# A change to a kernel

A Trainium2 kernel in raw Bass. Each change is traced through the code before it is run; then its result is given, and at the end why.

## The inputs

From the reference program:

~~~python
D_MODEL = 2048
BATCH = 1
SEQ = 256
DEPTH = 1
D_MIX = D_MODEL
D_CONF = D_MIX // 2
D_SC = D_MIX - D_CONF
CONF_KERNEL = 31
SC_KERNEL = 3
D_IN_PROJ = 2 * D_CONF + 3 * D_SC
PEER_HEADS = 8
N_KEYS = 128
N_EXPERTS = N_KEYS * N_KEYS
D_KEY = 256
D_HALF = D_KEY // 2
TOPK_HALF = 16
TOPK = 16
TOKEN_BLOCK = 128
LN_EPS = 1e-5
DEEPNORM_ALPHA = (2.0 * DEPTH) ** 0.25
DEEPNORM_BETA = (8.0 * DEPTH) ** -0.25
kernel_name = 'hybrid_conformer_shortconv_peer_layer'
_drawn_inputs = setup_inputs
def setup_inputs(seed: int = 0) -> dict:
    key = jax.random.key(seed)
    ks = jax.random.split(key, 20)
    f32 = jnp.float32
    L = DEPTH
    def nrm(k, shape, scale):
        return jax.random.normal(k, shape, f32) * scale
    return {
        'x': jax.random.normal(ks[0], (BATCH, SEQ, D_MODEL), f32),
        'w_in': nrm(ks[1], (L, D_MODEL, D_IN_PROJ), D_MODEL ** -0.5),
        'b_in': nrm(ks[2], (L, D_IN_PROJ), 0.02),
        'conf_conv_w': nrm(ks[3], (L, CONF_KERNEL, D_CONF), CONF_KERNEL ** -0.5),
        'conf_conv_b': nrm(ks[4], (L, D_CONF), 0.02),
        'conf_ln_g': 1.0 + nrm(ks[5], (L, D_CONF), 0.02),
        'conf_ln_b': nrm(ks[6], (L, D_CONF), 0.02),
        'sc_conv_w': nrm(ks[7], (L, SC_KERNEL, D_SC), SC_KERNEL ** -0.5),
        'sc_conv_b': nrm(ks[8], (L, D_SC), 0.02),
        'w_out': nrm(ks[9], (L, D_MIX, D_MODEL), D_MIX ** -0.5 * DEEPNORM_BETA),
        'b_out': nrm(ks[10], (L, D_MODEL), 0.02),
        'ln1_g': 1.0 + nrm(ks[11], (L, D_MODEL), 0.02),
        'ln1_b': nrm(ks[12], (L, D_MODEL), 0.02),
        'w_q': nrm(ks[13], (L, D_MODEL, PEER_HEADS * D_KEY), D_MODEL ** -0.5),
        'sub_keys': nrm(ks[14], (L, PEER_HEADS, 2, N_KEYS, D_HALF), D_HALF ** -0.5),
        'peer_u': nrm(ks[15], (L, N_EXPERTS, D_MODEL), D_MODEL ** -0.5),
        'peer_v': nrm(ks[16], (L, N_EXPERTS, D_MODEL), DEEPNORM_BETA),
        'ln2_g': 1.0 + nrm(ks[17], (L, D_MODEL), 0.02),
        'ln2_b': nrm(ks[18], (L, D_MODEL), 0.02),
    }
def setup_inputs(seed=0):
    import zlib
    import numpy as np
    out = dict(_drawn_inputs(seed))
    spreads = {}
    factors = {'conf_ln_g': 2.901, 'conf_ln_b': 3.508, 'sc_conv_b': 2.734, 'ln2_g': 2.826, 'ln2_b': 2.842}
    for name, (base, spread) in spreads.items():
        noise = np.random.default_rng([zlib.crc32(name.encode()), seed]).standard_normal(out[name].shape)
        drawn = base * np.exp(spread * noise) if base else spread * noise
        out[name] = __import__('jax').numpy.asarray(drawn.astype(out[name].dtype))
    for name, factor in factors.items():
        out[name] = (out[name] * factor).astype(out[name].dtype)
    return out
~~~

## The kernel

This version passes the check below. Parts that the changes do not touch are left out, as marked.

~~~python
import concourse.bass as bass
from concourse import mybir
from contextlib import ExitStack
P = 128
T = 256
TB = T // P
D = 2048
KT = D // P
HALF = KT // 2
CONF_TILES = 8
SC_TILES = 8
TAPS = 31
SC_TAPS = 3
HEADS = 8
TOPK = 16
N_KEYS = 128
DCH = 512
NCH = D // DCH
GROUP = 4
GROUPS = N_KEYS // GROUP
QUARTER = 32
GROUPS_Q = QUARTER // GROUP
BATCH = 8
PARTS = 2
LOWER = 2.0 ** 11
EXPONENT = 0x7F800000
FRACTION = 0x007FFFFF
ONE = 0x3F800000
ALPHA = 2.0 ** 0.25
EPS = 1e-5
RAW = 4
SPLIT = 4
LEAD = 3
HLEAD = LEAD + 1
AHEAD = 6
UP_FIRST = 8
UP_LOOPS = 8
U_CONF = 0
U_SC = U_CONF + 2 * 2 * CONF_TILES
U_OUT = U_SC + 3 * 2 * SC_TILES
U_Q = U_OUT + NCH * HALF
U_PRE = U_Q + 2 * 2 * HEADS
U_MAIN = U_PRE + AHEAD * GROUP * 2
STEP = 4
GSTEP = GROUP * STEP
U_TAIL = U_MAIN + (GROUPS - AHEAD) * GSTEP
U_END = U_TAIL + AHEAD * 2 * GROUP
X1_ORDER = [(0, 0), (0, 1), (0, 2), (1, 0), (1, 1), (0, 3), (1, 2), (1, 3)]
X1_HALF = 5
LN2_VECTOR = [(0, 0), (0, 1), (1, 0), (1, 1), (1, 2)]
LN2_POOL = [(0, 3), (0, 2), (1, 3)]
PC_B = 0
PC_CW = PC_B + 2 * CONF_TILES + 3 * SC_TILES
PC_CB = PC_CW + CONF_TILES * TAPS
PC_LG = PC_CB + CONF_TILES
PC_LB = PC_LG + CONF_TILES
PC_SW = PC_LB + CONF_TILES
PC_SB = PC_SW + SC_TILES * SC_TAPS
PC_END = PC_SB + SC_TILES
def build(nc, x_t, x_nat, w_in, w_out, w_q, u_w, v_w, params, sub_keys, b_out, ln1_g, ln1_b, ln2_g, ln2_b, out):
    f32 = mybir.dt.float32
    f32r = mybir.dt.float32r
    bf16 = mybir.dt.bfloat16
    f16 = mybir.dt.float16
    u32 = mybir.dt.uint32
    ALU = mybir.AluOpType
    ACT = mybir.ActivationFunctionType
    AX = mybir.AxisListType
    ds = bass.ds
    ctx = ExitStack()
    with ctx:
        def sb(name, shape, dt, where=ctx):
            return where.enter_context(nc.sbuf_tensor(name, shape, dt))
        def sem(name):
            return ctx.enter_context(nc.semaphore(name))
        raw = sb("raw", [P, RAW, HALF * P], f32)
        w_hi = [sb(f"w_hi{i}", [P, HALF * P], f32r) for i in range(SPLIT)]
        w_lo = [sb(f"w_lo{i}", [P, HALF * P], f32r) for i in range(SPLIT)]
        xt_hi = sb("xt_hi", [P, KT, T], f32r)
        xt_lo = sb("xt_lo", [P, KT, T], f32r)
        acc = sb("acc", [P, TB, D], f32)
        iota = sb("iota", [P, P], f32)
        iota_t = sb("iota_t", [P, P, BATCH], f16)
        ident = sb("ident", [P, P], f32)
        stats = sb("stats", [P, TB, NCH, 6], f32)
        mv = sb("mv", [P, TB, 2], f32)
        rstd = sb("rstd", [P, TB, 1], f32)
        neg_mean = sb("neg_mean", [P, TB, 1], f32)
        early = ExitStack()
# ... lines 90 to 143 left out
        bank = [ctx.enter_context(nc.psum_tensor(f"bank{i}", [P, DCH], f32)) for i in range(8)]
        y_banks = [[bank[6], bank[7]], [bank[4], bank[5]], [bank[1], bank[3]], [bank[0], bank[2]]]
        def x1_bank(b, d):
            return bank[d if b else NCH + d]
        USED0, GLU0, S0, TAPS0, SC0, GATES0 = 1, 2, 2, 1, 1, 2
        raw_in = [sem(f"raw_in{i}") for i in range(RAW)]
        hi_done = sem("hi_done")
        lo_done = [sem(f"lo_done{i}") for i in range(SPLIT)]
        used = sem("used")
        xt_in = [sem(f"xt_in{i}") for i in range(4)]
# ... lines 154 to 191 left out
        s_ready = sem("s_ready")
        rt = sem("rt")
        rt_exp_in = sem("rt_exp_in")
        rt_exp = sem("rt_exp")
        sel_done = sem("sel_done")
        sel_tr = sem("sel_tr")
        tabs_copied = sem("tabs_copied")
        tabs_done = sem("tabs_done")
        gelu_done = sem("gelu_done")
        oh_first = sem("oh_first")
        oh_chain = sem("oh_chain")
        oh1_first = sem("oh1_first")
        oh_done = sem("oh_done")
        g_done = sem("g_done")
        gates_up = sem("gates_up")
        gates_done = sem("gates_done")
        cf_done = sem("cf_done")
        chi_done = sem("chi_done")
        clo_done = sem("clo_done")
        acc_done = sem("acc_done")
        ln2_in = sem("ln2_in")
        ln2_rstd = sem("ln2_rstd")
        neg_done = sem("neg_done")
        normed = sem("normed")
        pool_ln = sem("pool_ln")
        fin = sem("fin")
        fin_pool = sem("fin_pool")
        y0_done = sem("y0_done")
        v0_done = sem("v0_done")
        out_done = sem("out_done")
        block = ctx.enter_context(nc.Block())
        PER_HEAD = 2 * 11 + 2 + 12
        def batches(g, j):
            if isinstance(g, int) and g == 0:
                for r in range(2):
                    n = 2 * j + r
                    yield n + T // BATCH, QUARTER, QUARTER, BATCH * n, n % 2
            else:
                q = (g + 1) // GROUPS_Q + 1
                n = GROUP * ((g + 1) % GROUPS_Q) + j
                yield GROUP * (g + 1) + j + T // BATCH, QUARTER * q, QUARTER * (q % 2), BATCH * n, j % 2
        def wait_lo(engine, u, slot_u):
            slot = slot_u % SPLIT
            engine.wait_ge(lo_done[slot], u - slot + SPLIT)
        def vector_takes(u):
            if U_Q <= u < U_PRE + 2 * UP_FIRST:
                return u % SPLIT == 0 and u != U_Q
            return u % 2 == 0
        @block.sync
        def _(sp):
            def load(slot, src, u=None):
                if u is not None:
                    wait_lo(sp, u - RAW, slot)
                sp.dma_start(raw[:, slot, :], src).then_inc(raw_in[slot], 16)
            def load_x(c):
                sp.dma_start(xt_raw[:, 4 * c:4 * c + 4, :], x_t[:, 4 * c:4 * c + 4, :]).then_inc(xt_in[c], 16)
            load(0, w_in[0])
            load_x(0)
            load_x(1)
            load(1, w_in[1])
            load_x(2)
            load_x(3)
            load(2, w_in[2])
            load(3, w_in[3])
            def stream(src, base, first, end):
                with sp.Fori(first // RAW, end // RAW) as i:
                    for s in range(RAW):
                        load(s, src[RAW * i + s], base + RAW * i + s)
            stream(w_in, 0, RAW, 4 * RAW)
            sp.dma_start(acc[:, :, :], x_nat.rearrange("(b p) d -> p b d", p=P)).then_inc(xn_in, 16)
            stream(w_in, 0, 4 * RAW, 7 * RAW)
            sp.dma_start(bo[:, :], b_out.to_broadcast([P, D])).then_inc(bo_in, 16)
            stream(w_in, 0, 7 * RAW, 10 * RAW)
            sp.dma_start(keys[:, :], sub_keys).then_inc(keys_in, 16)
            stream(w_in, 0, 10 * RAW, U_OUT)
            stream(w_out, U_OUT, 0, U_Q - U_OUT)
            for dst, src in ((ln_g, ln1_g), (ln_b, ln1_b)):
                sp.dma_start(dst, src.to_broadcast([P, D])).then_inc(ln1_in, 16)
            stream(w_q, U_Q, 0, U_PRE - U_Q)
            stream(u_w, U_PRE, 0, U_MAIN - U_PRE)
            with sp.Fori(0, (U_TAIL - U_MAIN) // STEP) as i:
                for s in range(STEP):
                    load(s, v_w[2 * i + s] if s < 2 else u_w[2 * AHEAD * GROUP + 2 * i + s - 2],
                         U_MAIN + STEP * i + s)
            with sp.Fori(0, (U_END - U_TAIL) // RAW) as i:
                for s in range(RAW):
                    load(s, v_w[2 * GROUP * (GROUPS - AHEAD) + RAW * i + s], U_TAIL + RAW * i + s)
            sp.wait_ge(cf_done, 24 * GROUP)
            for dst, src in ((ln2g, ln2_g), (ln2b, ln2_b)):
                sp.dma_start(dst, src.to_broadcast([P, D])).then_inc(ln2_in, 16)
            for n, (b, d) in enumerate(LN2_VECTOR):
                sp.wait_ge(fin, n + 1)
                sp.dma_start(out[b * P:(b + 1) * P, d * DCH:(d + 1) * DCH],
                             acc[:, b, d * DCH:(d + 1) * DCH]).then_inc(out_done, 16)
            sp.wait_ge(out_done, 16 * NCH * TB)
        @block.gpsimd
        def _(pool):
            nc.gpsimd.iota(iota[:, :], [[1, P]], base=0, channel_multiplier=0,
                           allow_small_or_imprecise_dtypes=True).then_inc(iota_done, 1)
            pool.wait_ge(iota_done, 1)
            nc.gpsimd.tensor_copy(iota_t[:, :, :], iota[:, :].unsqueeze(2).to_broadcast([P, P, BATCH]))\
                .then_inc(iota_done, 1)
            nc.gpsimd.memset(ident[:, :], 0.0).then_inc(pool_done, 1)
            nc.gpsimd.memset(ones[:, :], 1.0 / (CONF_TILES * P)).then_inc(pool_done, 1)
            nc.gpsimd.memset(apad[:, :, 0:TAPS - 1], 0.0).then_inc(pool_done, 1)
            nc.gpsimd.memset(scpad[:, 0:SC_TAPS - 1], 0.0).then_inc(pool_done, 1)
            pool.wait_ge(pool_done, 4)
            nc.gpsimd.affine_select(out=ident[:, :], in_=ident[:, :], compare_op=ALU.not_equal, fill=1.0,
                                    base=0, pattern=[[-1, P]], channel_multiplier=1).then_inc(pool_done, 1)
            def stream_rest(first, end):
                assert first % RAW == 0 and end % RAW == 0
                with pool.Fori(first // RAW, end // RAW) as i:
                    for s in range(RAW):
                        if not vector_takes(end - RAW + s):
                            pool.wait_ge(hi_done, RAW * i + s + 1)
                            nc.gpsimd.tensor_tensor(w_lo[s][:, :], raw[:, s, :], w_hi[s][:, :].bitcast(f32),
                                                    ALU.subtract).then_inc(lo_done[s], SPLIT)
            stream_rest(0, U_Q)
            pool.wait_ge(hi_done, U_Q + 1)
            nc.gpsimd.tensor_tensor(w_lo[0][:, :], raw[:, 0, :], w_hi[0][:, :].bitcast(f32),
                                    ALU.subtract).then_inc(lo_done[0], SPLIT)
            stream_rest(U_Q, U_PRE + 2 * UP_FIRST)
            stream_rest(U_PRE + 2 * UP_FIRST, U_END)
            pool.wait_ge(ln2_in, 32)
            for n, (b, d) in enumerate(LN2_POOL):
                sl = slice(d * DCH, (d + 1) * DCH)
                pool.wait_ge(normed, 2 * n + 2)
                nc.gpsimd.tensor_tensor(acc[:, b, sl], acc[:, b, sl], ln2g[:, sl], ALU.mult).then_inc(pool_ln, 1)
                pool.wait_ge(pool_ln, n + 1)
                nc.gpsimd.tensor_tensor(acc[:, b, sl], acc[:, b, sl], ln2b[:, sl], ALU.add).then_inc(fin_pool, 1)
        @block.scalar
        def _(act):
            def hi(u, slot_u):
                act.wait_ge(raw_in[slot_u % RAW], 16 // RAW * (u - slot_u % RAW) + 16)
                if not isinstance(u, int) or u >= SPLIT:
                    act.wait_ge(used, USED0 + u - (SPLIT - 1))
                nc.scalar.activation(w_hi[slot_u % SPLIT][:, :], raw[:, slot_u % RAW, :], ACT.Copy).then_inc(hi_done, 1)
            def x_hi(c):
                act.wait_ge(xt_in[c], 16)
                nc.scalar.activation(xt_hi[:, 4 * c:4 * c + 4, :], xt_raw[:, 4 * c:4 * c + 4, :],
                                     ACT.Copy).then_inc(xhi_done, 1)
            hi(0, 0)
            act.dma_start(prm[:, :], params).then_inc(prm_in, 16)
            x_hi(0)
            x_hi(1)
            hi(1, 1)
            x_hi(2)
            x_hi(3)
            hi(2, 2)
            hi(3, 3)
            act.wait_ge(prm_in, 16)
            with act.Fori(0, CONF_TILES // 2) as i:
                for b in range(2):
                    u = U_CONF + 8 * i + 4 * b
                    t = 2 * i + b
                    for s in range(3):
                        hi(u + HLEAD + s, U_CONF + 4 * b + HLEAD + s)
                    act.wait_ge(used, USED0 + u + 4)
                    act.wait_ge(glu_done, GLU0 + t - 1)
                    nc.scalar.activation(sig[:, b, :], bank[2 + b][:, 0:T], ACT.Sigmoid,
                                         bias=prm[:, ds(PC_B + 2 * t + 1, 1)]).then_inc(sig_done, 1)
                    hi(u + HLEAD + 3, U_CONF + 4 * b + HLEAD + 3)
            for s in range(2):
# ... lines 355 to 370 left out
            def stream_hi(first, n):
                for u in range(first, first + n):
                    hi(u, u)
            o = U_OUT + HLEAD
            stream_hi(o + 2, 7)
            act.wait_ge(cen_done, 1)
# ... lines 377 to 402 left out
            with act.Fori(0, HEADS // 2) as i:
                for b in range(4):
                    u = U_Q + 8 * i + 2 * b
                    t = 4 * i + b
                    hi(u + HLEAD, U_Q + 2 * b + HLEAD)
                    act.wait_ge(used, USED0 + u + 2)
                    act.wait_ge(s_ready, SC0 + t)
                    nc.scalar.activation(q_t[b % 2][:, :], bank[b % 2][:, 0:T], ACT.Copy).then_inc(qt_done, 1)
                    hi(u + HLEAD + 1, U_Q + 2 * b + HLEAD + 1)
            def gelu(c, bank_no, u_next, again=True):
                act.wait_ge(used, USED0 + u_next)
                if again:
                    act.wait_ge(clo_done, c - AHEAD * GROUP + 1)
                nc.scalar.activation(stash[:, ds(c % (AHEAD * GROUP), 1), :].rearrange("p a t -> p (a t)"),
                                     bank[bank_no][:, 0:T], ACT.Gelu).then_inc(gelu_done, 1)
            def gates_out(m, slot, t0, b):
                act.wait_ge(g_done, m + 1)
                nc.scalar.activation(gates[:, ds(slot, QUARTER), ds(t0, BATCH)].rearrange("p e t -> p t e"),
                                     bank[2 + b][:, :].rearrange("p (t w e) -> p t w e", w=2, e=QUARTER)[:, :, 0, :],
                                     ACT.Copy).then_inc(gates_up, 1)
            def coef_hi(c, r, j):
                act.wait_ge(cf_done, c + 1)
                nc.scalar.activation(c_hi[r][:, j, :],
                                     stash[:, ds(c % (AHEAD * GROUP), 1), :].rearrange("p a t -> p (a t)"),
                                     ACT.Copy).then_inc(chi_done, 1)
# ... lines 428 to 438 left out
            def up_pair(i, last):
                u = U_PRE + 2 * UP_FIRST + 4 * i + HLEAD
                ur = U_PRE + 2 * UP_FIRST + HLEAD
                for n in range(4):
                    m = 4 * i + n
                    if not (last and n == 3):
                        gates_out(m, 0, BATCH * m, n % 2)
                    if last and n == 2:
# ... lines 447 to 452 left out
            with act.Fori(0, UP_LOOPS - 1) as i:
                up_pair(i, False)
            up_pair(UP_LOOPS - 1, True)
            def group(g, par, ups, builds):
                for j in range(GROUP):
                    if ups:
                        u, ur = U_MAIN + GSTEP * g + STEP * j, U_MAIN + STEP * j
                    else:
                        u, ur = U_TAIL + 2 * GROUP * (g - GROUPS + AHEAD) + 2 * j, U_TAIL + 2 * j
                    if not (isinstance(g, int) and g == GROUPS - 1):
                        coef_hi(GROUP * (g + 1) + j, (par + 1) % 2, j)
                    n = STEP if ups else 2
                    for s in range(n):
                        if s == n - 1 and builds:
                            for m, _, slot, t0, r in batches(g, j):
                                gates_out(m, slot, t0, r)
                        if not (isinstance(u, int) and u + HLEAD + s >= U_END):
                            hi(u + HLEAD + s, ur + HLEAD + s)
                    if ups:
                        gelu(GROUP * (g + AHEAD) + j, j % 2, u + STEP)
            group(0, 0, True, True)
            with act.Fori(0, 11) as p:
                for b in range(2):
                    group(2 * p + 1 + b, 1 + b, True, True)
            for g in range(23, GROUPS - AHEAD):
                group(g, g % 2, True, False)
            with act.Fori((GROUPS - AHEAD) // 2, GROUPS // 2 - 1) as p:
                for b in range(2):
                    group(2 * p + b, b, False, False)
            for g in range(GROUPS - 2, GROUPS):
                group(g, g % 2, False, False)
            n_normed = 0
            for b in range(TB):
                act.wait_ge(ln_var, TB + b + 1)
                nc.scalar.activation(rstd[:, b, :], mv[:, b, 1:2], ACT.Sqrt).then_inc(ln_std, 1)
                nc.scalar.activation(neg_mean[:, b, :], mv[:, b, 0:1], ACT.Copy, scale=-1.0).then_inc(neg_done, 1)
                act.wait_ge(neg_done, b + 1)
                mine = [d for block, d in LN2_POOL if block == b]
                for d in mine:
                    nc.scalar.activation(acc[:, b, d * DCH:(d + 1) * DCH], acc[:, b, d * DCH:(d + 1) * DCH],
                                         ACT.Identity, bias=neg_mean[:, b, :]).then_inc(normed, 1)
                    n_normed += 1
                    act.wait_ge(ln2_rstd, b + 1)
                    act.wait_ge(normed, n_normed)
                    nc.scalar.activation(acc[:, b, d * DCH:(d + 1) * DCH], acc[:, b, d * DCH:(d + 1) * DCH],
                                         ACT.Copy, scale=rstd[:, b, :]).then_inc(normed, 1)
                    n_normed += 1
            for n, (b, d) in enumerate(LN2_POOL):
                act.wait_ge(fin_pool, n + 1)
                act.dma_start(out[b * P:(b + 1) * P, d * DCH:(d + 1) * DCH],
                              acc[:, b, d * DCH:(d + 1) * DCH]).then_inc(out_done, 16)
        @block.vector
        def _(dve):
            tt = nc.vector.tensor_tensor
            ts = nc.vector.tensor_scalar
            stt = nc.vector.scalar_tensor_tensor
            def lo(u, slot_u):
                if vector_takes(slot_u):
                    dve.wait_ge(hi_done, u + 1)
                    tt(w_lo[slot_u % SPLIT][:, :], raw[:, slot_u % RAW, :], w_hi[slot_u % SPLIT][:, :].bitcast(f32),
                       ALU.subtract).then_inc(lo_done[slot_u % SPLIT], SPLIT)
            def stream_lo(first, n):
                for u in range(first, first + n):
                    lo(u, u)
            credits = ((used, USED0), (glu_done, GLU0), (s_done, S0), (taps_done, TAPS0), (s_ready, SC0),
                       (gates_done, GATES0))
            for n, (credit, count) in enumerate(credits):
                nc.vector.memset(stats[:, 0, 0, n:n + 1], 0.0).then_inc(credit, count)
            def x_lo(c):
                dve.wait_ge(xhi_done, c + 1)
                tt(xt_lo[:, 4 * c:4 * c + 4, :], xt_raw[:, 4 * c:4 * c + 4, :],
                   xt_hi[:, 4 * c:4 * c + 4, :].bitcast(f32), ALU.subtract).then_inc(xlo_done, 1)
            lo(0, 0)
            for c in range(4):
                x_lo(c)
            lo(2, 2)
            dve.wait_ge(prm_in, 16)
            dve.wait_ge(pool_done, 5)
            def tap(t, k, first_wait):
                a = apad[:, ds(t, 1), k:k + T]
                w = prm[:, ds(PC_CW + TAPS * t + k, 1)]
                s = cacc[:, k % 2, ds(t, 1), :]
                dve.wait_ge(taps_done, TAPS0 + first_wait)
                if k == 0:
                    i = ts(s, a, w, prm[:, ds(PC_CB + t, 1)], ALU.mult, ALU.add)
                elif k == 1:
                    i = ts(s, a, w, None, ALU.mult)
                else:
                    i = stt(s, a, w, s, ALU.mult, ALU.add)
                i.then_inc(taps_done, 1)
            chain = [0]
            def link(ins):
                chain[0] += 1
                ins.then_inc(ln_chain, 1)
                return chain[0]
            def chunk(b, d):
                return acc[:, b, d * DCH:(d + 1) * DCH]
            def add_chunk(b, d, psum):
                return link(tt(chunk(b, d), psum[:, :], chunk(b, d), ALU.add))
            def chunk_stats(b, d, added):
                dve.wait_ge(ln_chain, added)
                return link(nc.vector.bn_stats(stats[:, b, d, :], chunk(b, d)))
            def moments(b):
                dve.wait_ge(ln_chain, chain[0])
                dve.wait_ge(ln_chain, link(nc.vector.bn_aggr(mv[:, b, :],
                                                             stats[:, b, :, :].rearrange("p c s -> p (c s)"))))
                nc.vector.tensor_scalar_add(mv[:, b, 1:2], mv[:, b, 1:2], EPS).then_inc(ln_var, 1)
            def inverse(b, count):
                dve.wait_ge(ln_std, count)
                return link(nc.vector.reciprocal(rstd[:, b, :], rstd[:, b, :]))
            def centre(b, d, g):
                return link(stt(chunk(b, d), chunk(b, d), mv[:, b, 0:1], g[:, d * DCH:(d + 1) * DCH],
                                ALU.subtract, ALU.mult))
            def scale(b, d, b_, needs, done):
                dve.wait_ge(ln_chain, needs)
                stt(chunk(b, d), chunk(b, d), rstd[:, b, :], b_[:, d * DCH:(d + 1) * DCH],
                    ALU.mult, ALU.add).then_inc(done, 1)
            def x1_lo(n):
                b, d = X1_ORDER[n]
                dve.wait_ge(x1hi_done, n + 1)
                tt(xt_lo[:, 4 * d:4 * d + 4, b * P:(b + 1) * P], x1_bank(b, d)[:, :].rearrange("p (k t) -> p k t", t=P),
                   xt_hi[:, 4 * d:4 * d + 4, b * P:(b + 1) * P].bitcast(f32), ALU.subtract).then_inc(x1lo_done, 1)
            H1 = 14
            stream_lo(U_CONF + LEAD, 4)
            with dve.Fori(0, CONF_TILES // 2) as i:
                for b in range(2):
                    u = U_CONF + 8 * i + 4 * (b + 1) + LEAD
                    t = 2 * i + b
                    dve.wait_ge(sig_done, t + 1)
# ... lines 582 to 584 left out
                    for s in range(4):
                        for k in range(H1 * s // 4, H1 * (s + 1) // 4):
                            tap(t, k, H1 * t + max(k - 1, 0))
                        lo(u + s, U_CONF + 4 * (b + 1) + LEAD + s)
            dve.wait_ge(xn_in, 16)
            dve.wait_ge(bo_in, 16)
            for b in range(TB):
                stt(acc[:, b, :], acc[:, b, :], ALPHA, bo[:, :], ALU.mult, ALU.add).then_inc(xres_done, 1)
                stream_lo(U_SC + LEAD + 4 + b, 1)
            T1 = H1 * CONF_TILES
            H2 = TAPS - H1
            LO_AT = (1, 4, 7, 10, 13, H2 - 1)
            MIX_AT = 9
            with dve.Fori(0, SC_TILES // 4) as i:
                for b in range(4):
                    u = U_SC + 24 * i + 6 * (b + 1) + LEAD
                    t = 4 * i + b
                    col = PC_B + 2 * CONF_TILES + 3 * t
                    def short_conv(step):
                        if step == 0:
                            return stt(scpad[:, 2:2 + T], bank[b % 2][:, 0:T], prm[:, ds(col, 1)], hval[:, b % 2, :],
                                       ALU.add, ALU.mult)
                        if step == 1:
                            return ts(sct[:, 0, :], scpad[:, 0:T], prm[:, ds(PC_SW + 3 * t, 1)],
                                      prm[:, ds(PC_SB + t, 1)], ALU.mult, ALU.add)
                        if step < 4:
                            tap_no = step - 1
                            return stt(sct[:, (step + 1) % 2, :], scpad[:, tap_no:tap_no + T],
                                       prm[:, ds(PC_SW + 3 * t + tap_no, 1)], sct[:, step % 2, :], ALU.mult, ALU.add)
                        return stt(smix[:, :], bank[4 + b % 2][:, 0:T], prm[:, ds(col + 2, 1)], sct[:, 0, :],
                                   ALU.add, ALU.mult)
                    dve.wait_ge(h_done, t + 1)
                    for k in range(H2):
# ... lines 618 to 622 left out
                        if k in LO_AT:
                            s = LO_AT.index(k)
                            lo(u + s, U_SC + 6 * (b + 1) + LEAD + s)
                        if k == MIX_AT:
                            dve.wait_ge(s_hi_done, t + 1)
                            tt(mix_lo[:, ds(CONF_TILES + t, 1), :].rearrange("p a t -> p (a t)"), smix[:, :],
                               mix_hi[:, ds(CONF_TILES + t, 1), :].bitcast(f32).rearrange("p a t -> p (a t)"),
                               ALU.subtract).then_inc(s_done, 1)
            o = U_OUT + LEAD
            dve.wait_ge(taps_done, TAPS0 + T1 + H2 * CONF_TILES)
            tt(cacc[:, 0, :, :], cacc[:, 0, :, :], cacc[:, 1, :, :], ALU.add).then_inc(cconv_done, 1)
            dve.wait_ge(cconv_done, 1)
            def sum_tiles(src, done):
                n = CONF_TILES // 2
                tt(cacc[:, 1, 0:n, :], cacc[:, src, 0:n, :], cacc[:, src, n:2 * n, :], ALU.add).then_inc(done, 1)
                for k in range(1, 3):
                    n //= 2
                    dve.wait_ge(done, k)
                    tt(cacc[:, 1, 0:n, :], cacc[:, 1, 0:n, :], cacc[:, 1, n:2 * n, :], ALU.add).then_inc(done, 1)
# ... lines 642 to 644 left out
            tt(cacc[:, 0, :, :], cacc[:, 0, :, :], bank[0][:, 0:T].unsqueeze(1).to_broadcast([P, CONF_TILES, T]),
               ALU.subtract).then_inc(cen_done, 1)
            dve.wait_ge(sq_done, 1)
            sum_tiles(1, sqsum_done)
# ... lines 649 to 660 left out
            for h in range(2):
                dve.wait_ge(a_hi_done, h + 1)
                tt(mix_lo[:, 4 * h:4 * h + 4, :], cacc[:, 1, 4 * h:4 * h + 4, :],
                   mix_hi[:, 4 * h:4 * h + 4, :].bitcast(f32), ALU.subtract).then_inc(a_lo_done, 1)
                stream_lo(o + 14 + h, 1)
            lo_next = o + 16
            dve.wait_ge(xres_done, 2)
            for d in range(NCH - 1):
                stream_lo(lo_next, o + 21 + 4 * d - lo_next)
                lo_next = o + 21 + 4 * d
                dve.wait_ge(used, USED0 + U_OUT + 4 * (NCH + d + 1))
                added = [add_chunk(b, d, y_banks[d][b]) for b in range(TB)]
                for b in range(TB):
                    chunk_stats(b, d, added[b])
            stream_lo(lo_next, U_Q + LEAD - lo_next)
            d = NCH - 1
            dve.wait_ge(y0_done, 1)
# ... lines 678 to 686 left out
            scale(0, 2, ln_b, c02, x1_done)
            dve.wait_ge(used, USED0 + U_Q)
            chunk_stats(1, d, add_chunk(1, d, y_banks[d][1]))
            moments(1)
# ... lines 691 to 707 left out
            NEG = -3.0e38
            def top16(src, rest, v, idx, first):
# ... lines 710 to 717 left out
                for n, step in enumerate(steps):
                    for b in range(TB):
                        if needs[n] is not None:
                            dve.wait_ge(rt, first + 2 * needs[n] + b + 1)
                            dve.nop(nofuse=True)
                        step(b).then_inc(rt, 1)
            dve.wait_ge(iota_done, 2)
            dve.wait_ge(x1lo_done, 8)
            stream_lo(U_Q + LEAD, 6 - LEAD)
            nc.vector.tensor_copy(iota16[:, :, :], iota[:, 0:TOPK].unsqueeze(2).to_broadcast([P, TOPK, TOPK]))\
                .then_inc(iota_done, 1)
            nc.vector.memset(ssum[:, :, :], 0.0).then_inc(rt, PER_HEAD)
            with dve.Fori(0, HEADS // 2) as i:
                for b4 in range(4):
# ... lines 732 to 734 left out
                    dve.wait_ge(s_ready, SC0 + t + 1)
                    dve.nop(nofuse=True)
                    top16(lambda b: bank[2 + b4 % 2][:, b * P:(b + 1) * P],
                          lambda b: srest[:, b, :],
                          lambda b, e: hv[b4 % 2][:, b, 8 * e:8 * e + 8],
                          lambda b, e: hidx[b4 % 2][:, b, 8 * e:8 * e + 8], r0)
                    lo(U_Q + 8 * i + 2 * b4 + 6, U_Q + 2 * b4 + 6)
                    dve.wait_ge(rt, r0 + 10)
                    nc.vector.tensor_copy(hidx_f[:, :, ds(t, 1), :].rearrange("p b a k -> p b (a k)"),
                                          hidx[b4 % 2][:, :, :]).then_inc(rt, 1)
                    if b4 % 2:
# ... lines 746 to 751 left out
                        dve.wait_ge(rt, r1 + 2)
                        dve.nop(nofuse=True)
                        top16(lambda b: cand[:, b, :, :].rearrange("p a k -> p (a k)"),
                              lambda b: crest[:, b, :],
# ... lines 756 to 762 left out
            R = [PER_HEAD * (HEADS + 1)]
            def link_rt(ins):
                R[0] += 1
                ins.then_inc(rt, 1)
            lo_units = [u for u in range(U_PRE + 5, U_PRE + 2 * UP_FIRST + LEAD) if vector_takes(u)]
            def lo_next_unit():
                u = lo_units.pop(0)
                lo(u, u)
            dve.wait_ge(rt, R[0])
            tt(sel[:, 2], tv[:, :, :, :], tv[:, :, :, 0:1].to_broadcast([P, TB, HEADS, TOPK]),
               ALU.subtract).then_inc(rt_exp_in, 1)
            link_rt(nc.vector.tensor_single_scalar(tab_u[:, 0], tci[:, :, :, :], 4, ALU.logical_shift_right))
            link_rt(nc.vector.tensor_single_scalar(tab_u[:, 1], tci[:, :, :, :], 15, ALU.bitwise_and))
# ... lines 776 to 780 left out
            def matches(n):
                half, b = decodes[n]
                link_rt(tt(eq[n % 2][:, :, :, :], tab_f[:, half, b].unsqueeze(2).to_broadcast([P, HEADS, TOPK, TOPK]),
                        iota16[:, :, :].unsqueeze(1).to_broadcast([P, HEADS, TOPK, TOPK]), ALU.is_equal))
# ... lines 785 to 821 left out
            dve.wait_ge(tabs_done, 5)
            tt(gate_r[:, :], gate_m[:, :].bitcast(f32), gate_t[:, 0, :], ALU.subtract).then_inc(tabs_done, 1)
            dve.wait_ge(tabs_done, 6)
            nc.vector.tensor_scalar_mul(gate_t[:, 1, :], gate_r[:, :], LOWER).then_inc(tabs_done, 1)
            dve.wait_ge(tabs_done, 7)
            dve.wait_ge(tabs_copied, 2)
            def onehot2(m, key0, t0):
                if not (isinstance(m, int) and m == 0):
                    dve.wait_ge(oh_chain, m)
                tt(oh2[:, :, :], iota_t[:, ds(key0, QUARTER), :],
                   tab2[:, ds(t0, BATCH)].unsqueeze(1).to_broadcast([P, QUARTER, BATCH]), ALU.is_equal)\
                    .then_inc(oh_first, 1)
            def onehot1(m, t0, b):
                if not (isinstance(m, int) and m < 2):
                    dve.wait_ge(g_done, m - 1)
                tt(oh1[b][:, :, :], iota_t[:, :, :],
                   tab1[:, ds(t0, BATCH)].unsqueeze(1).to_broadcast([P, P, BATCH]), ALU.is_equal).then_inc(oh1_first, 1)
            def gated(m, t0, b):
                dve.wait_ge(oh1_first, m + 1)
                tt(oh1[b][:, :, :], oh1[b][:, :, :],
                   gate_p[:, ds(t0, BATCH)].unsqueeze(1).to_broadcast([P, P, BATCH]), ALU.mult).then_inc(oh_done, 1)
                dve.wait_ge(oh_first, m + 1)
                tt(oh2g[b][:, :, :, :], oh2[:, :, :].unsqueeze(1).to_broadcast([P, PARTS, QUARTER, BATCH]),
                   gate_t[:, :, ds(t0, BATCH)].unsqueeze(2).to_broadcast([P, PARTS, QUARTER, BATCH]),
                   ALU.mult).then_inc(oh_chain, 1)
            def build(m, key0, t0, b):
                onehot2(m, key0, t0)
                onehot1(m, t0, b)
                gated(m, t0, b)
            def gates_add(m, slot, t0, b):
                dve.wait_ge(gates_up, m + 1)
                sl = gates[:, ds(slot, QUARTER), ds(t0, BATCH)].rearrange("p e t -> p t e")
                stt(sl, bank[2 + b][:, :].rearrange("p (t w e) -> p t w e", w=2, e=QUARTER)[:, :, 1, :],
                    1.0 / LOWER, sl, ALU.mult, ALU.add).then_inc(gates_done, 1)
# ... lines 856 to 859 left out
            def stashed(c):
                return stash[:, ds(c % (AHEAD * GROUP), 1), :].rearrange("p a t -> p (a t)")
            def coef(c, slot, gates_needed):
                dve.wait_ge(gelu_done, c + 1)
                dve.wait_ge(gates_done, GATES0 + gates_needed)
                tt(stashed(c), stashed(c), gates[:, ds(slot, 1), :].rearrange("p a t -> p (a t)"),
                   ALU.mult).then_inc(cf_done, 1)
            def coef_lo(c, r, j):
                dve.wait_ge(chi_done, c + 1)
                tt(c_lo[r][:, j, :], stashed(c), c_hi[r][:, j, :].bitcast(f32), ALU.subtract).then_inc(clo_done, 1)
            def first_coefficients():
                for c in range(0, GROUP, 2):
                    for n in range(c, c + 2):
                        coef(n, n, T // BATCH)
                    for n in range(c, c + 2):
                        coef_lo(n, 0, n)
            def up_pair(i, last):
                u = U_PRE + 2 * UP_FIRST + 4 * i + LEAD
                ur = U_PRE + 2 * UP_FIRST + LEAD
                for n in range(2 if last else 4):
                    m = 4 * i + n
                    gates_add(m, 0, BATCH * m, n % 2)
                    build(m + 2, 0, BATCH * (m + 2), n % 2)
                    lo(u + n, ur + n)
                if last:
                    for n in range(2, 4):
                        gates_add(4 * i + n, 0, BATCH * (4 * i + n), n % 2)
                    first_coefficients()
                    for n in range(2, 4):
                        lo(u + n, ur + n)
            with dve.Fori(0, UP_LOOPS - 1) as i:
                up_pair(i, False)
            up_pair(UP_LOOPS - 1, True)
            dve.wait_ge(xres_done, 3)
            for n in range(2):
                build(T // BATCH + n, QUARTER, BATCH * n, n)
            def add_v(u_next, c, b2):
                dve.wait_ge(used, USED0 + u_next)
                for b in range(TB):
                    sl = acc[:, b, c * DCH:(c + 1) * DCH]
                    i = tt(sl, bank[4 + 2 * (b2 % 2) + b][:, :], sl, ALU.add)
                i.then_inc(acc_done, 1)
            def group(g, par, ups, builds):
                g_last = isinstance(g, int) and g == GROUPS - 1
                more = not g_last
                for j in range(GROUP):
                    if ups:
# ... lines 907 to 911 left out
                    if isinstance(g, int) and g == 0:
                        coef(c, GROUP + j, T // BATCH)
                        lo(u + LEAD, ur + LEAD)
                        coef_lo(c, 1, j)
                        for s in range(1, 3):
                            lo(u + LEAD + s, ur + LEAD + s)
                        add_v(u + 2, j, j)
                        for m, key0, slot, t0, r in turn:
                            gates_add(m, slot, t0, r)
                            if m + 2 < 2 * GROUP + T // BATCH:
                                build(m + 2, key0, t0 + 2 * BATCH, r)
                        lo(u + LEAD + 3, ur + LEAD + 3)
                        continue
                    m, key0, slot, t0, r = turn[0] if builds else (None,) * 5
                    def split(s):
                        if not (isinstance(u, int) and u + LEAD + s >= U_END):
                            lo(u + LEAD + s, ur + LEAD + s)
                    if more:
                        coef(c, GROUP * ((g + 1) % (2 * GROUPS_Q)) + j, (T // BATCH) * ((g + 1) // GROUPS_Q + 1))
# ... lines 931 to 953 left out
                    if builds:
                        gates_add(m, slot, t0, j % 2)
            group(0, 0, True, True)
            with dve.Fori(0, 11) as p:
                for b in range(2):
                    group(2 * p + 1 + b, 1 + b, True, True)
            for g in range(23, GROUPS - AHEAD):
                group(g, g % 2, True, False)
            with dve.Fori((GROUPS - AHEAD) // 2, GROUPS // 2 - 1) as p:
                for b in range(2):
# ... lines 964 to 989 left out
        def _(pe):
            mm = nc.tensor.matmul
            def stationary_unit(u, slot_u, half, dst, x_ready=None):
                wait_lo(pe, u, slot_u)
                hi_w, lo_w = w_hi[slot_u % SPLIT], w_lo[slot_u % SPLIT]
                for k in range(HALF):
                    kk = HALF * half + k
# ... lines 997 to 1022 left out
            def out_units(u0, k0, d, first, last):
                whole = not (last and d == NCH - 1)
                for n, blocks in [(n, [0, 1]) for n in range(4)] if whole else [(n, [b]) for b in (0, 1) for n in range(4)]:
                    wait_lo(pe, u0 + n, u0 + n)
                    hi_w, lo_w = w_hi[(u0 + n) % SPLIT], w_lo[(u0 + n) % SPLIT]
                    for k in range(2):
                        kk = k0 + 2 * n + k
                        if u0 < U_OUT + 4:
                            pe.wait_ge(s_done, S0 + kk - CONF_TILES + 1)
                        if u0 == U_OUT + 4 * NCH and k == 0:
                            pe.wait_ge(a_lo_done, n // 2 + 1)
                        st, en = first and n == 0 and k == 0, last and n == 3 and k == 1
# ... lines 1035 to 1045 left out
            for d in range(2):
                out_units(U_OUT + 4 * d, CONF_TILES, d, True, False)
            pe.wait_ge(csum_done, 3)
            mm(bank[0][:, 0:T], ones[:, :], cacc[:, 1, 0, :], start=True, stop=True).then_inc(mean_done, 1)
            out_units(U_OUT + 8, CONF_TILES, 2, True, False)
            pe.wait_ge(sqsum_done, 3)
            mm(bank[2][:, 0:T], ones[:, :], cacc[:, 1, 0, :], start=True, stop=True).then_inc(var_done, 1)
            pe.wait_ge(veps_done, 1)
            out_units(U_OUT + 12, CONF_TILES, 3, True, False)
            for d in range(NCH):
                out_units(U_OUT + 16 + 4 * d, 0, d, False, True)
            pe.wait_ge(pool_done, 5)
            def transpose_x1(n):
                b, d = X1_ORDER[n]
                pe.wait_ge(x1_done, n + 1)
                for k in range(4):
                    i = nc.tensor.transpose(x1_bank(b, d)[:, k * P:(k + 1) * P],
                                            acc[:, b, d * DCH + k * P:d * DCH + (k + 1) * P], ident[:, :])
                i.then_inc(x1_tr, 1)
# ... lines 1065 to 1067 left out
            def scores(t, b4, h_pair):
                pe.wait_ge(qt_done, t + 1)
                pe.wait_ge(rt, PER_HEAD * (2 * h_pair + b4 // 2) + 11 * (b4 % 2) + 6)
                for b in range(TB):
                    i = mm(bank[2 + b4 % 2][:, b * P:(b + 1) * P], q_t[b4 % 2][:, b * P:(b + 1) * P],
                           keys[:, ds(N_KEYS * t, N_KEYS)], start=True, stop=True)
                i.then_inc(s_ready, 1)
            def q_tiles(i, last):
                for b4 in range(4):
                    n = 2 * b4
                    stationary_unit(U_Q + 8 * i + n + 1, U_Q + n + 1, 1, bank[b4 % 2][:, 0:T])
                    if not (last and b4 == 3):
                        stationary_unit(U_Q + 8 * i + n + 2, U_Q + n + 2, 0, bank[(b4 + 1) % 2][:, 0:T])
                    scores(4 * i + b4, b4, i)
            pe.wait_ge(x1lo_done, X1_HALF)
            stationary_unit(U_Q, U_Q, 0, bank[0][:, 0:T])
            for n in range(X1_HALF, TB * NCH):
                transpose_x1(n)
            pe.wait_ge(x1lo_done, 8)
            with pe.Fori(0, HEADS // 2 - 1) as i:
                q_tiles(i, False)
            q_tiles(HEADS // 2 - 1, True)
            def up(c, c_ring, u, ur, between=None):
                if not (isinstance(c, int) and c < 2):
                    pe.wait_ge(gelu_done, c - 1)
                for h in range(2):
                    stationary_unit(u + h, ur + h, h, bank[c_ring % 2][:, 0:T])
                    if h == 0 and between:
                        between()
            def transpose_selections():
                pe.wait_ge(sel_done, 1)
                for w in range(3):
                    for b in range(TB):
                        i = nc.tensor.transpose(bank[4 + w][:, b * P:(b + 1) * P],
                                                sel[:, w, b].rearrange("p h k -> p (h k)"), ident[:, :])
                i.then_inc(sel_tr, 1)
            for c in range(UP_FIRST):
                up(c, c, U_PRE + 2 * c, U_PRE + 2 * c, transpose_selections if c == UP_FIRST - 1 else None)
            def gate_batch(m, b):
                pe.wait_ge(oh_done, m + 1)
                pe.wait_ge(oh_chain, m + 1)
                if not (isinstance(m, int) and m < 2):
                    pe.wait_ge(gates_done, GATES0 + m - 1)
                for t in range(BATCH):
                    i = mm(bank[2 + b][:, 2 * t * QUARTER:2 * (t + 1) * QUARTER], oh1[b][:, :, t],
                           oh2g[b][:, :, :, t].rearrange("p w e -> p (w e)"), start=True, stop=True)
                i.then_inc(g_done, 1)
            def up_pair(i, last):
                for b in range(2):
                    m = 4 * i + 2 * b
                    u, ur = U_PRE + 2 * UP_FIRST + 4 * i + 2 * b, U_PRE + 2 * UP_FIRST + 2 * b
                    gate_batch(m, 0)
                    if last and b:
                        gate_batch(m + 1, 1)
                        up(UP_FIRST + 2 * i + b, b, u, ur)
                    else:
                        up(UP_FIRST + 2 * i + b, b, u, ur, lambda: gate_batch(m + 1, 1))
            with pe.Fori(0, UP_LOOPS - 1) as i:
                up_pair(i, False)
            up_pair(UP_LOOPS - 1, True)
            def down(n, par, j, u, ur, free):
                if free:
                    pe.wait_ge(acc_done, n - 1)
                last = isinstance(n, int) and n == GROUPS * GROUP - 1
                for h, blocks in ((0, [0]), (1, [0]), (0, [1]), (1, [1])) if last else ((0, [0, 1]), (1, [0, 1])):
                    wait_lo(pe, u + h, ur + h)
                    if j == 0:
                        pe.wait_ge(clo_done, n + 2 * h + 2)
                    hi_w, lo_w = w_hi[(ur + h) % SPLIT], w_lo[(ur + h) % SPLIT]
                    for e in range(2):
                        w1, w2 = hi_w[:, e * DCH:(e + 1) * DCH], lo_w[:, e * DCH:(e + 1) * DCH]
# ... lines 1139 to 1149 left out
            def group(g, par, ups, builds):
                first = isinstance(g, int) and g == 0
                for j in range(GROUP):
                    if ups:
                        u, ur = U_MAIN + GSTEP * g + STEP * j, U_MAIN + STEP * j
                    else:
                        u, ur = U_TAIL + 2 * GROUP * (g - GROUPS + AHEAD) + 2 * j, U_TAIL + 2 * j
                    down(GROUP * g + j, par % 2, j, u, ur, not (first and j < 2))
                    turn = list(batches(g, j)) if builds else []
                    if len(turn) == 2:
                        gate_batch(turn[0][0], turn[0][4])
                    if ups:
                        up(GROUP * (g + AHEAD) + j, j, u + 2, ur + 2,
                           (lambda: gate_batch(turn[-1][0], turn[-1][4])) if builds else None)
            group(0, 0, True, True)
            with pe.Fori(0, 11) as p:
                for b in range(2):
                    group(2 * p + 1 + b, 1 + b, True, True)
            for g in range(23, GROUPS - AHEAD):
                group(g, g % 2, True, False)
            with pe.Fori((GROUPS - AHEAD) // 2, GROUPS // 2 - 1) as p:
                for b in range(2):
# ... lines 1172 to 1174 left out
_OUT_SHAPE = (1, T, D)
def kernel(**inputs):
# ... lines 1177 to 1183 left out
    def stationary_units(w):
        n = w.shape[1] // P
        return w.reshape(2, HALF, P, n, P).transpose(3, 0, 2, 1, 4)
# ... lines 1187 to 1212 left out
    for name, value in laid.items():
        value = _np.ascontiguousarray(value)
        arrays[f"in_{name}_dram"] = value
        args.append(nc.dram_tensor(f"in_{name}_dram", value.shape, _mybir.dt.from_np(value.dtype),
                                   kind="ExternalInput").ap())
    args.append(nc.dram_tensor("out_dram", _OUT_SHAPE[1:], _mybir.dt.float32, kind="ExternalOutput").ap())
# ... lines 1219 to 1222 left out
~~~

## The check

Each version is built for the chip and then run in the instruction-level simulator with its race detector on. The run must end, and the outputs must be finite and agree with the reference within bounds. A version can fail by a data race, a semaphore race, a deadlock, NaN or inf, wrong values, a read of memory that it has not written, or a refusal by the build. The simulator fills memory that was never written with NaN and refuses most reads of bytes that still belong to an earlier tile. The race detector takes semaphore waits and drains, with what follows from them, as order. Queue order serves between TensorE's matmuls and transposes, except in the row-tile case below; on another engine it does not order a compute instruction's write after an earlier compute instruction's read, whatever the distance. It also counts as data races, when nothing orders them, two engines on one PSUM bank and 32-partition quadrant, reads included; two matmuls from different row tiles of one tiling mode into one bank and quadrant; and two Pool instructions in which different Q7 cores both read or both write the same 16 partitions, the cores being counted from each operand's start partition. A wait on an engine's compute instruction covers its earlier compute instructions. Most reads of SBUF or PSUM bytes last written under another tensor's name are refused, padding included.

## Change 1, to the kernel above

~~~diff
--- before.py
+++ after.py
@@ -41,6 +41,7 @@
 U_Q = U_OUT + NCH * HALF
 U_PRE = U_Q + 2 * 2 * HEADS
 U_MAIN = U_PRE + AHEAD * GROUP * 2
+U_CONV = U_OUT + LEAD + 6
 STEP = 4
 GSTEP = GROUP * STEP
 U_TAIL = U_MAIN + (GROUPS - AHEAD) * GSTEP
@@ -234,6 +235,8 @@
             slot = slot_u % SPLIT
             engine.wait_ge(lo_done[slot], u - slot + SPLIT)
         def vector_takes(u):
+            if u < U_CONV:
+                return True
             if U_Q <= u < U_PRE + 2 * UP_FIRST:
                 return u % SPLIT == 0 and u != U_Q
             return u % 2 == 0
@@ -306,7 +309,14 @@
                             pool.wait_ge(hi_done, RAW * i + s + 1)
                             nc.gpsimd.tensor_tensor(w_lo[s][:, :], raw[:, s, :], w_hi[s][:, :].bitcast(f32),
                                                     ALU.subtract).then_inc(lo_done[s], SPLIT)
-            stream_rest(0, U_Q)
+            first_loop = -(-U_CONV // RAW) * RAW
+            for u in range(U_CONV, first_loop):
+                if not vector_takes(u):
+                    pool.wait_ge(hi_done, u + 1)
+                    nc.gpsimd.tensor_tensor(w_lo[u % SPLIT][:, :], raw[:, u % RAW, :],
+                                            w_hi[u % SPLIT][:, :].bitcast(f32),
+                                            ALU.subtract).then_inc(lo_done[u % SPLIT], SPLIT)
+            stream_rest(first_loop, U_Q)
             pool.wait_ge(hi_done, U_Q + 1)
             nc.gpsimd.tensor_tensor(w_lo[0][:, :], raw[:, 0, :], w_hi[0][:, :].bitcast(f32),
                                     ALU.subtract).then_inc(lo_done[0], SPLIT)
@@ -523,8 +533,11 @@
                 tt(xt_lo[:, 4 * c:4 * c + 4, :], xt_raw[:, 4 * c:4 * c + 4, :],
                    xt_hi[:, 4 * c:4 * c + 4, :].bitcast(f32), ALU.subtract).then_inc(xlo_done, 1)
             lo(0, 0)
-            for c in range(4):
-                x_lo(c)
+            x_lo(0)
+            x_lo(1)
+            lo(1, 1)
+            x_lo(2)
+            x_lo(3)
             lo(2, 2)
             dve.wait_ge(prm_in, 16)
             dve.wait_ge(pool_done, 5)
~~~

### Trace

**Step 1. The hunks.**
- Hunk 1 adds `U_CONV = U_OUT + LEAD + 6`.
- Hunk 2 makes `vector_takes(u)` true for every `u < U_CONV`. It decides who writes `w_lo[slot]`, reads `raw[:, slot]` and increments `lo_done[slot]`.
- Hunk 3 starts the Pool loop at `first_loop`, with single Pool units before it.
- Hunk 4 interleaves `lo(1, 1)` on Vector between `x_lo(1)` and `x_lo(2)`.

**Step 2. The numbers.** U_SC = 32, U_OUT = 32 + 48 = 80, U_Q = 112, U_PRE = 144. U_CONV = 80 + 3 + 6 = 89. `first_loop` = 23 * 4 = 92. `LEAD`, `U_OUT` and `U_CONV` are defined in usable order. No buffer is added.

**Step 3. Is every unit split exactly once?** Vector issues:
- `lo(0)`, `lo(1)`, `lo(2)`, then `stream_lo(3, 4)` for 3..6.
- The conformer loop: `u = 8 * i + 4 * (b + 1) + 3`, which gives 7..10 first, 15..18 in the third tile, 35..38 last. The constant `slot_u` runs over 7..14, all below 89, so every call emits.
- `stream_lo(U_SC + LEAD + 4 + b, 1)`: 39 and 40.
- The short-conv loop: 41..46 first, 83..88 last. Its `slot_u` is 41..64, all taken.

That is 0..88 without a gap. Pool takes 89 and 91 singly, since 90 is even. `stream_rest(92, 112)` tests `end - RAW + s` = 108..111, so it takes the odd slots 93..111. Vector's calls from 89 on are partly left out, but the rule for them is unchanged. The Pool's unit 112 and the two later loops keep their tests (156..159, and high values).

**Step 4. Is the start free of a cycle?** Scalar's order is hi(0), x_hi(0), x_hi(1), hi(1), x_hi(2), x_hi(3), hi(2), hi(3). Vector's `lo(1, 1)` waits `hi_done` >= 2, the second hi. It needs only `raw_in[1]`, loaded by `load(1, w_in[1])` with no wait. `x_lo(2)` then waits `xhi_done` >= 3, which Scalar reaches freely. Loads 4 and 5 wait for lo(0) and lo(1), both early. Nothing circular here.

**Step 5. The conformer loop.** For t = 0, Vector waits `sig_done` >= 1. The sigmoid waits `used` >= 1 + 4, so units 0..3 must be consumed; lo(3) is issued before on Vector. Scalar's hi(4), hi(5), hi(6) need units 0, 1, 2. Then Vector issues lo(7)..lo(10). hi(7) follows the sigmoid; hi(10) needs unit 6, split already. For t = 1 the sigmoid needs units 4..7, and lo(7) precedes that wait in Vector order. At t = 7, lo(35)..lo(38) repeat this shape. The waits for 7 and 9 are each weaker than the following one for 8 and 10, with only taps between.

**Step 6. The loads beside it.** Vector waits `xn_in` and `bo_in` after lo(38). SP issues the `bo` load after load 27, which waits lo(23). Vector has passed that. Units 28..38 come from loads 28..38, issued after `bo`, and need lo up to 34. No closed cycle.

**Step 7. The short-conv loop, where order matters.** `LO_AT = (1, 4, 7, 10, 13, 16)` now emits all six; before, s = 1, 3, 5. The new one at k = 7 is unit 43 + 6t, and it comes before `MIX_AT = 9`, which waits `s_hi_done`. Could hi(43 + 6t) stand on Scalar behind the copy of `smix` that Vector has yet to produce? Scalar's loop is left out, as are the lines that place `short_conv` steps. The visible `stream_hi(o + 2, 7)` begins at 86, so the eighth tile ends by hi(85), and that unit's consumption need is unit 81. The order between the hi and the copy inside a tile is not printed, so no cycle can be shown. `LO_AT` already holds a place for each of the six units.

**Step 8. The last tile by hand.** t = 7: lo(83) at k = 1, lo(85) at k = 7, lo(87) at k = 13. hi(87) needs unit 83 used. Unit 83 is `out_units` n = 3, kk = 14 and 15, which waits `s_done` >= 2 + 8, that is the mix of t = 7. That mix is at k = 9, before k = 13, so it closes. hi(85) needs unit 81, kk = 10 and 11, so `s_done` >= 2 + 4, met by tile 3. hi(86) needs unit 82, tiles up to 5. lo(88) at k = 16 needs unit 84, and lo(84) was at k = 4. The tensor queue reaches the mean matmul after unit 87, whose lo precedes Vector's column sums.

**Step 9. Are the increments ordered at the handover?** `lo_done[1]` gets unit 85 from Vector and unit 89 from Pool. Pool waits `hi_done` >= 90; hi(89) waits `used` >= 1 + 86, so unit 85 was consumed after `wait_lo` saw Vector's increment. `lo_done[3]` with 87 and 91 is the same. The totals stay 4 per unit: after 85 the value is 84 + 4 = 88, equal to `u - slot + SPLIT`.

**Step 10. Data hazards.** Vector's write of `w_lo[1]` for unit 5 follows `hi_done` >= 6, and hi(5) waits for unit 1's use, which covers the tensor reads. SP overwrites `raw[:, 1]` only after `lo_done[1]`. Pool's write of unit 89 over Vector's of 85 is ordered by the chain of step 9. `tap` keeps its `taps_done` waits; more instructions between taps remove no wait. Pool's memsets still precede `pool_done` 5, for which Vector waits.

**Step 11. Legality.** The Pool operands are `raw`, `w_hi` and `w_lo`, all SBUF. The Trainium skill's PSUM page bars GpSimd from PSUM; none is touched. The Vector form is the one already used by even units.

**Step 12. Weighing.** The riskiest access is the lo at k = 7, ahead of the mix, whose Scalar side is unprinted. The handover at 85/89 is closed by `act.wait_ge(used, USED0 + u - (SPLIT - 1))`. No fault follows from the printed lines. The forecast is a pass, with a deadlock in the short-conv loop as the main alternative.

Verdict before the run: it passes the check (chance of passing: 80 in 100).

### Result

The version passed the check. It also gave the right result on a Trainium2 chip.

## Why change 1 passed

A near version deadlocked:

~~~text
DeadlockException: Deadlock detected!
simulate(): machine quiescent with 5 timeline(s) still parked — deadlock:
  Core 0: ACT waits for SP, SP waits for PL, PL waits for ACT.
  The program has branches, so an instruction said to be still to come may never run.
  Core 0: ACT is stuck at I-571 (RegisterAlu, just before kernel.py:338): raw_in1 (Sem101) is 16 and must be >= 32. SP I-80 (DMACopy, kernel.py:248) would add 16, but comes 1 instruction after I-11889, where SP is stuck; 8 more instructions would add to it.
[cut]
~~~

From that version to this one:

~~~diff
--- before.py
+++ after.py
@@ -534,6 +534,9 @@
                    xt_hi[:, 4 * c:4 * c + 4, :].bitcast(f32), ALU.subtract).then_inc(xlo_done, 1)
             lo(0, 0)
-            for c in range(4):
-                x_lo(c)
+            x_lo(0)
+            x_lo(1)
+            lo(1, 1)
+            x_lo(2)
+            x_lo(3)
             lo(2, 2)
             dve.wait_ge(prm_in, 16)
~~~

The change makes `vector_takes(u)` true for every unit below `U_CONV` = 89 and starts the Pool at 89. Each unit below 89 therefore needs an explicit `lo` call on Vector. Vector's loops and `stream_lo` calls cover 3..88, with `lo(0, 0)` and `lo(2, 2)` before them. Unit 1, formerly split by the Pool, is covered only by the added `lo(1, 1)`. The call sits after `x_lo(1)`. Its wait, `hi_done` >= 2, needs only `hi(1, 1)`, whose raw data comes from an unconditional load.

The near version lacks that call, so nobody gives unit 1's increment to `lo_done[1]`. `load(1, ...)` for unit 5 waits for `lo_done[1]` >= 1 - 1 + 4 = 4, and SP parks. `hi` for unit 5 waits for `raw_in[1]` >= 4 * (5 - 1) + 16 = 32. The message shows exactly this: "raw_in1 (Sem101) is 16 and must be >= 32", with SP stuck one instruction before the DMA that would add 16. The message's "SP waits for PL, PL waits for ACT" likely refers to the Pool's later increment of `lo_done[1]` at unit 89, which itself needs `hi_done` >= 90; the cut text does not name that pair.

The deciding rule comes from the code: each unit must be split exactly once. The loads and TensorE wait on that count in `wait_lo`, and Scalar depends on it through `raw_in` and `used`.

The trace in hindsight. Step 3 decided it: the count "0..88 without a gap" includes `lo(1)`, and Step 4 ties loads 4 and 5 to lo(0) and lo(1), the link broken in the near version. Step 7 rested on left-out Scalar lines and on unprinted `short_conv` placement, and said so. The pass settles its doubt about the `lo` at k = 7 ahead of `MIX_AT`: no deadlock arises there in the simulator, and the chip run also gave the right result. The handover in Step 9 recounts correctly: units 1, 5, ..., 85 are 22 units, so `lo_done[1]` stands at 88, and `hi` of unit 89 waits for `used` >= 87, which includes unit 85.

To carry over. When a predicate that divides numbered units between two engines is changed, list every unit with the call that now handles it, prologue units included. A unit claimed by the predicate but issued by no call stops every engine that waits on its count.
